# A change to a kernel

A Trainium2 kernel in Tile for eight cores. Each change is traced through the code before it is run; then its result is given, and at the end why.

## The inputs

From the reference program:

~~~python
D_MODEL = 1024
BATCH = 1
SEQ = 128
DEPTH = 1
DEC_BATCH = 1
DEC_SEQ = 2048
PAST_LEN = 128
GRID_W = 64
N_MIXERS = 2
HGRN_EXPAND = 128
HGRN_HEADS = D_MODEL // HGRN_EXPAND
HGRN_DK = HGRN_EXPAND
HGRN_DV = D_MODEL // HGRN_HEADS
CHUNK = 32
N_HGRN = (DEPTH + N_MIXERS - 1) // N_MIXERS
N_CONV = DEPTH // N_MIXERS
CONV_W = 3
D_FF = 2816
N_MOD = 6
EPS = 1e-6
kernel_name = "hybrid_hgrn2_shortconv_dit_step"
_drawn_inputs = setup_float32
def setup_float32(seed: int = 0) -> dict:
    key = jax.random.key(0)
    ks = jax.random.split(key, 22)
    hk = HGRN_HEADS * HGRN_DK
    hv = HGRN_HEADS * HGRN_DV
    def nrm(k, shape, scale):
        return jax.random.normal(k, shape, jnp.float32) * scale
    return {
        "x_prompt": nrm(ks[0], (BATCH, SEQ, D_MODEL), 1.0),
        "x_sample": nrm(ks[1], (DEC_BATCH, DEC_SEQ, D_MODEL), 1.0),
        "state_hgrn": nrm(ks[2], (DEC_BATCH, N_HGRN, 2, HGRN_HEADS, HGRN_DK, HGRN_DV), 0.5),
        "c": nrm(ks[3], (DEC_BATCH, D_MODEL), 1.0),
        "c_ctx": nrm(ks[4], (D_MODEL,), 1.0),
        "ada_w": nrm(ks[5], (DEPTH, D_MODEL, N_MOD * D_MODEL), 0.5 * D_MODEL ** -0.5),
        "ada_b": nrm(ks[6], (DEPTH, N_MOD * D_MODEL), 0.02),
        "norm_mix_w": 1.0 + nrm(ks[7], (DEPTH, D_MODEL), 0.05),
        "norm_ffn_w": 1.0 + nrm(ks[8], (DEPTH, D_MODEL), 0.05),
        "hgrn_w_in": nrm(ks[9], (N_HGRN, D_MODEL, 3 * hk + 2 * hv), D_MODEL ** -0.5),
        "hgrn_lower_bounds": nrm(ks[10], (2, N_HGRN + 1, hk), 0.1),
        "hgrn_gnorm_w": 1.0 + nrm(ks[11], (N_HGRN, HGRN_DV), 0.05),
        "hgrn_w_out": nrm(ks[12], (N_HGRN, hv, D_MODEL), hv ** -0.5),
        "sconv_w_in": nrm(ks[13], (N_CONV, D_MODEL, 3 * D_MODEL), D_MODEL ** -0.5),
        "sconv_conv_w": nrm(ks[14], (N_CONV, CONV_W, D_MODEL), CONV_W ** -0.5),
        "sconv_conv_b": nrm(ks[15], (N_CONV, D_MODEL), 0.01),
        "sconv_w_out": nrm(ks[16], (N_CONV, D_MODEL, D_MODEL), D_MODEL ** -0.5),
        "ffn_w_up": nrm(ks[17], (DEPTH, D_MODEL, 2 * D_FF), D_MODEL ** -0.5),
        "ffn_conv_w": nrm(ks[18], (DEPTH, CONV_W, D_FF), CONV_W ** -0.5),
        "ffn_conv_b": nrm(ks[19], (DEPTH, D_FF), 0.01),
        "ffn_w_down": nrm(ks[20], (DEPTH, D_FF, D_MODEL), D_FF ** -0.5),
        "final_norm_w": 1.0 + nrm(ks[21], (D_MODEL,), 0.05),
    }
def setup_float32(seed=0):
    import zlib
    import numpy as np
    out = dict(_drawn_inputs(seed))
    spreads = {}
    factors = {'state_hgrn': 8.0, 'norm_ffn_w': 4.145, 'hgrn_gnorm_w': 5.545, 'ffn_conv_b': 26.512}
    for name, (base, spread) in spreads.items():
        noise = np.random.default_rng([zlib.crc32(name.encode()), seed]).standard_normal(out[name].shape)
        drawn = base * np.exp(spread * noise) if base else spread * noise
        out[name] = __import__('jax').numpy.asarray(drawn.astype(out[name].dtype))
    for name, factor in factors.items():
        out[name] = (out[name] * factor).astype(out[name].dtype)
    return out
def setup_inputs():
    return {k: jnp.asarray(v).astype(jnp.bfloat16) for k, v in setup_float32(0).items()}
~~~

## The kernel

This version passes the check below.

~~~python
from contextlib import ExitStack
import numpy as np
import ml_dtypes
from concourse import mybir
import concourse.bass as bass
BF = mybir.dt.bfloat16
F32 = mybir.dt.float32
I16 = mybir.dt.int16
ALU = mybir.AluOpType
AF = mybir.ActivationFunctionType
EPS = 1e-6
GRP = [list(range(8))]
NPRE = 3
def input_shard_spec():
    eight = ("core_a", "core_b", "hbm")
    return {
        "state_hgrn": (None, None, None, eight, None, None),
        "hgrn_lower_bounds": (None, None, eight),
        "ada_w": (None, None, eight),
    }
def kernel(tc, ins, outs):
    nc = tc.nc
    out_p, out_s, out_st = outs
    ident_np = np.eye(128, dtype=np.float32).astype(ml_dtypes.bfloat16)
    s_i = np.arange(128)[:, None]
    t_i = np.arange(128)[None, :]
    m1 = np.stack([s_i <= t_i, s_i >= t_i], axis=1).astype(np.int16)
    mask_np = np.stack([m1, m1], axis=1)
    hm = np.ones((8, 128, 18), np.float32)
    hm[0, :, 0] = 0.0
    hm[7, :, 17] = 0.0
    ident_d = nc.inline_tensor(ident_np, name="ident_c")
    mask_d = nc.inline_tensor(mask_np, name="mask_c")
    hm_d = nc.inline_tensor(hm.astype(ml_dtypes.bfloat16), name="halo_c")
    def allgather(dst, src):
        with tc.collective(replica_groups=GRP, shared_outs=[dst], sems=1) as cc:
            (recv,) = cc.sems
            inc = cc.remote_dma_broadcast_einops(dst, src, remote_sem=recv, repeat="R p f -> S p R f")
            cc.wait_inc(recv, inc, acquire=[dst])
    def alltoall(dst, src):
        with tc.collective(replica_groups=GRP, shared_outs=[dst], sems=1) as cc:
            (recv,) = cc.sems
            inc = cc.remote_dma_broadcast_einops(dst, src, remote_sem=recv, rearrange="R p S f -> S p R f")
            cc.wait_inc(recv, inc, acquire=[dst])
    def after(inst, other):
        tc.add_manual_dep(
            inst.ins, other.ins.name,
            mybir.DependencyInfo(mybir.DependencyClass.Sync, mybir.DependencyReason.DATA), reason="load order")
    with ExitStack() as st:
        C = st.enter_context(tc.sbuf_pool(name="persist", bufs=1))
        F = st.enter_context(tc.sbuf_pool(name="ffn", bufs=2))
        PS = st.enter_context(tc.psum_pool(name="ps", bufs=1))
        def ps_pj(shape, name, dt=F32):
            return PS.tile(shape, dt, tag="pj", name=name, bufs=2)
        def ps_sc(shape, name, dt=F32):
            return PS.tile(shape, dt, tag="sc", name=name, bufs=2)
        ident = C.tile([128, 128], BF, name="ident")
        masks = C.tile([128, 2, 2, 128], I16, name="masks")
        hmask = C.tile([128, 18], BF, name="hmask")
        ones = C.tile([128, 128], BF, name="ones")
        zc = C.tile([128, 512], F32, name="zc")
        nhalf = C.tile([128, 4], F32, name="nhalf")
        vT = C.tile([128, 168], F32, name="vT")
        csT = C.tile([128, 16], BF, name="csT")
        mods = C.tile([128, 48, 2], F32, name="mods")
        lbc = C.tile([128, 6], F32, name="lbc")
        gws = C.tile([128, 1], F32, name="gws")
        A1 = C.tile([128, 8, 2], F32, name="A1")
        A2 = C.tile([128, 8, 2], F32, name="A2")
        xT = C.tile([128, 8, 2, 128], BF, name="xT")
        xTp = C.tile([128, 8, 18], BF, name="xTp")
        wo = C.tile([128, 8, 1024], BF, name="wo", tag="wo")
        wu_t = [C.tile([128, 8, 2, 256], BF, name=f"wu{i}") for i in range(NPRE)]
        oR = [C.tile([128, 8, 128], BF, name=f"oR{p}") for p in range(2)]
        oRp = C.tile([128, 8, 18], BF, name="oRp")
        NC_ = 280
        PC = 131
        SETS = [(0, 149), (149, 131)]
        x2 = C.tile([128, 8, NC_], F32, name="x2")
        h2 = C.tile([128, 8, NC_], BF, name="h2")
        act0 = C.tile([128, 22, 147], BF, name="act0")
        hS = [C.tile([128, 8, 8, 128], BF, name=f"hS{b}", tag=f"hS{b}") for b in range(2)]
        win = None
        w_up = ins["ffn_w_up"][0].rearrange("(k p) (h f) -> p k h f", p=128, h=2)
        w_dn = ins["ffn_w_down"][0].rearrange("(k p) d -> p k d", p=128)
        md = lambda j, s, m: mods[:, j * 8 + m, s:s + 1]
        P1 = ExitStack()
        pool = P1.enter_context(tc.sbuf_pool(name="ph1", bufs=1))
        win = pool.tile([128, 8, 5, 128], BF, name="win")
        hmp = pool.tile([128, 8, 128], BF, name="hmp")
        s0 = pool.tile([128, 2, 128], BF, name="s0")
        Sb = [pool.tile([128, 2, 2, 128], BF, name=f"Sb{i}") for i in range(2)]
        eb1 = [pool.tile([128, 512], F32, name=f"eb{d}") for d in range(2)]
        opp = pool.tile([128, 130], BF, name="opp")
        ffb = [[pool.tile([128, 516], F32, name=f"ff{d}{i}") for i in range(2)] for d in range(2)]
        hm_t = [pool.tile([128, 8, 128], BF, name=f"hm{b}", tag=f"hm{b}") for b in range(2)] + [hmp]
        for d in range(2):
            for i in range(2):
                nc.gpsimd.memset(ffb[d][i][:, 0:1], 1.0)
                nc.gpsimd.memset(ffb[d][i][:, 129:130], 1.0)
                nc.gpsimd.memset(ffb[d][i][:, 513:514], 1.0)
        for d in (1, 0):
            nc.gpsimd.memset(eb1[d][:], 0.0)
            nc.gpsimd.memset(eb1[d][:].rearrange("p (c t) -> p c t", t=64)[:, :, 31 + d], 1.0)
        for t in (Sb[0], opp, Sb[1]):
            nc.gpsimd.memset(t[:], 0.0)
        for t in (x2, h2):
            for c in (0, 149):
                nc.gpsimd.memset(t[:, :, c:c + 131:65], 0.0)
        P0 = ExitStack()
        su = P0.enter_context(tc.sbuf_pool(name="su", bufs=1))
        vA = su.tile([72, 128], BF, name="vA")
        vB = su.tile([109, 128], BF, name="vB")
        xb = [su.tile([128, 1024], BF, name=f"xb{b}") for b in range(3)]
        ada = su.tile([128, 8, 768], BF, name="ada")
        xs = ins["x_sample"][0]
        row = lambda ap: ap.rearrange("(k p) -> k p", p=128)
        nc.scalar.dma_start(out=ident[:], in_=ident_d[:, :])
        nc.sync.dma_start(out=vA[0:8, :], in_=row(ins["c"][0]))
        nc.sync.dma_start(out=vA[8:16, :], in_=row(ins["c_ctx"][:]))
        nc.scalar.dma_start(out=vA[16:24, :], in_=row(ins["norm_mix_w"][0]))
        nc.sync.dma_start(out=vA[24:72, :], in_=row(ins["ada_b"][0]))
        adav = ins["ada_w"][0].rearrange("(k p) f -> p k f", p=128)
        nc.sync.dma_start(out=ada[:, :, 0:384], in_=adav[:, :, 0:384])
        pid = nc.sync.partition_id()
        nc.sync.dma_start(out=xb[1][:], in_=xs[bass.ds(pid * 128 + 1024, 128), :])
        nc.sync.dma_start(out=ada[:, :, 384:768], in_=adav[:, :, 384:768])
        nc.sync.dma_start(out=xb[0][:], in_=xs[bass.ds(pid * 128, 128), :])
        nc.sync.dma_start(out=xb[2][:], in_=ins["x_prompt"][0])
        winv = ins["hgrn_w_in"][0].rearrange("(k p) (j f) -> p k j f", p=128, j=5)
        nc.sync.dma_start(out=s0[:], in_=ins["state_hgrn"][0, 0, :, 0].rearrange("d k v -> k d v"))
        wl = [nc.sync.dma_start(out=win[:, :, j, :], in_=winv[:, :, j, bass.ds(pid * 128, 128)]) for j in (2, 3, 1, 0, 4)]
        late = wl[2:]
        late.append(nc.sync.dma_start(out=masks[:], in_=mask_d[:, :, :, :]))
        late.append(nc.sync.dma_start(out=hmask[:], in_=hm_d[bass.ds(pid, 1), :, :].rearrange("o p f -> (o p) f")))
        nc.gpsimd.dma_start(out=vB[104:105, :], in_=ins["hgrn_gnorm_w"][:, :])
        nc.gpsimd.dma_start(out=vB[105:109, :], in_=ins["hgrn_lower_bounds"][:, :, :].rearrange("d l p -> (d l) p"))
        nc.gpsimd.dma_start(out=vB[0:8, :], in_=row(ins["norm_ffn_w"][0]))
        nc.gpsimd.dma_start(out=vB[8:16, :], in_=row(ins["final_norm_w"][:]))
        nc.gpsimd.dma_start(out=vB[16:82, :], in_=ins["ffn_conv_w"][0].rearrange("w (k p) -> (w k) p", p=128))
        nc.gpsimd.dma_start(out=vB[82:104, :], in_=row(ins["ffn_conv_b"][0]))
        xpp = su.tile([128, 8, 130], BF, name="xpp")
        nc.gpsimd.memset(xpp[:, :, 0:130:129], 0.0)
        mr = su.tile([128, 8, 12], F32, name="mr")
        flat = lambda t: t[:].rearrange("p r k t -> p r (k t)")
        cctx = tc.collective(replica_groups=GRP, shared_outs=[mr[:], flat(hS[1]), flat(hS[0])], sems=3)
        cc = cctx.__enter__()
        def gather(i, dst, src):
            inc = cc.remote_dma_broadcast_einops(dst, src, remote_sem=cc.sems[i], repeat="R p f -> S p R f")
            cc.wait_inc(cc.sems[i], inc, acquire=[dst])
        mf = tc.manual_schedule(engines={mybir.EngineType.PE, mybir.EngineType.Activation, mybir.EngineType.DVE, mybir.EngineType.Pool})
        mf.__enter__()
        nc.vector.memset(nhalf[:], -0.5)
        nc.vector.memset(ones[:], 1.0)
        wrm = su.tile([128, 1], F32, name="wrm")
        nc.scalar.activation(wrm[:], nhalf[:, 0:1], AF.Silu)
        nc.vector.memset(zc[:], 0.0)
        nc.vector.memset(zc[:].rearrange("p (c t) -> p c t", t=32)[:, :, 0], 1.0)
        ss = su.tile([128, 3], F32, name="ss")
        rs = [su.tile([128, 1], F32, name=f"rs{b}") for b in range(3)]
        xn = [su.tile([128, 1024], BF, name=f"xn{b}") for b in range(3)]
        scr = [su.tile([128, 1024], BF, name=f"scr{b}") for b in range(2)]
        px = {}
        def sumsq(b, eng):
            if eng is nc.vector:
                nc.vector.scalar_tensor_tensor(out=scr[0][:], in0=xb[b][:], scalar=1.0, in1=xb[b][:], op0=ALU.mult, op1=ALU.mult, accum_out=ss[:, b:b + 1])
            else:
                nc.scalar.activation(scr[1][:], xb[b][:], AF.Square, accum_out=ss[:, b:b + 1])
        def rstd(b):
            nc.vector.tensor_scalar(ss[:, b:b + 1], ss[:, b:b + 1], 1024.0 * EPS, None, ALU.add)
            nc.gpsimd.tensor_tensor(out=rs[b][:], in0=ss[:, b:b + 1], in1=nhalf[:, 0:1], op=ALU.pow)
        def norm(b):
            nc.vector.tensor_scalar(xn[b][:], xb[b][:], rs[b][:, 0:1], 32.0, ALU.mult, ALU.mult)
            f = ps_pj if b else (lambda sh, nm, dt: PS.tile(sh, dt, tag="po", name=nm, bufs=2))
            px[b] = [f([128, 5, 128], "pxv", BF), (f if b != 1 else ps_sc)([128, 3, 128], "pxa", BF)]
            for k in range(8):
                nc.tensor.transpose(px[b][k // 5][:, k % 5, :], xn[b][:, k * 128:(k + 1) * 128], ident[:])
        def modulate(b):
            s = 1 if b == 2 else 0
            for k in range(8):
                if k >= 5:
                    nc.scalar.activation(hm_t[b][:, k, :], px[b][1][:, k - 5, :], AF.Identity, scale=A1[:, k, s:s + 1], bias=md(0, s, k))
                else:
                    r = nc.vector.tensor_scalar(hm_t[b][:, k, :], px[b][0][:, k, :], A1[:, k, s:s + 1], md(0, s, k), ALU.mult, ALU.add)
            return r
        pt = PS.tile([128, 4, 128], BF, tag="kt", name="pt")
        nc.tensor.transpose(pt[:, 0, 0:72], vA[:, :], ident[0:72, 0:72])
        nc.scalar.activation(csT[:], pt[:, 0, 0:16], AF.Silu)
        nc.vector.tensor_copy(out=vT[:, 0:56], in_=pt[:, 0, 16:72])
        pm = PS.tile([128, 512], F32, tag="kv", name="pm")
        sumsq(1, nc.scalar)
        rstd(1)
        for j in range(6):
            for k in range(8):
                nc.tensor.matmul(pm[:, j * 2:j * 2 + 2], lhsT=ada[:, k, j * 128:(j + 1) * 128], rhs=csT[:, k::8],
                                 start=(k == 0), stop=(k == 7))
        norm(1)
        modm = su.tile([128, 12], F32, name="modm")
        mi = nc.vector.tensor_copy(out=modm[:], in_=pm[:, 0:12])
        for l in wl[:2]:
            after(l, mi)
        gather(0, mr[:], modm[:])
        sumsq(0, nc.scalar)
        sumsq(2, nc.vector)
        rstd(0)
        rstd(2)
        norm(0)
        norm(2)
        nmw, nfw, fnw = vT[:, 0:8], vT[:, 56:64], vT[:, 64:72]
        cw = lambda tap, i: vT[:, 72 + tap * 22 + i:72 + tap * 22 + i + 1]
        cb = lambda i: vT[:, 138 + i:138 + i + 1]
        nc.vector.tensor_tensor(out=mods[:], in0=mr[:].rearrange("p r (j s) -> p (r j) s", s=2),
                                in1=vT[:, 8:56].unsqueeze(2).broadcast_to([128, 48, 2]), op=ALU.add)
        nc.vector.scalar_tensor_tensor(out=A1[:], in0=mods[:, 8:16, :], scalar=1.0, in1=nmw.unsqueeze(2).broadcast_to([128, 8, 2]),
                                       op0=ALU.add, op1=ALU.mult)
        modulate(1)
        gather(1, flat(hS[1]), hm_t[1][:].rearrange("p k t -> p (k t)"))
        he = modulate(0)
        for l in late:
            after(l, he)
        gather(2, flat(hS[0]), hm_t[0][:].rearrange("p k t -> p (k t)"))
        nc.tensor.transpose(pt[:, 1, 0:109], vB[:, :], ident[0:109, 0:109])
        nc.vector.tensor_copy(out=vT[:, 56:165], in_=pt[:, 1, 0:109])
        ldf = su.tile([128, 2], F32, name="ldf")
        lv = vT[:, 161:165].rearrange("p (d l) -> p d l", d=2)
        nc.vector.tensor_tensor(out=ldf[:], in0=lv[:, :, 0], in1=lv[:, :, 1], op=ALU.subtract)
        nc.scalar.activation(ldf[:], ldf[:], AF.Tanh, scale=0.5)
        nc.vector.tensor_scalar(lbc[:, 0:2], ldf[:], -0.25, 0.25, ALU.mult, ALU.add)
        nc.vector.tensor_scalar(lbc[:, 2:4], ldf[:], 0.25, 0.75, ALU.mult, ALU.add)
        nc.vector.tensor_scalar(lbc[:, 4:6], ldf[:], 0.25, -0.25, ALU.mult, ALU.add)
        nc.vector.tensor_scalar(gws[:], vT[:, 160:161], float(np.sqrt(128.0)), None, ALU.mult)
        modulate(2)
        nc.vector.tensor_scalar(A2[:], mods[:, 32:40, :], 1.0, 32.0, ALU.add, ALU.mult)
        nc.vector.tensor_tensor(out=A2[:], in0=A2[:], in1=nfw.unsqueeze(2).broadcast_to([128, 8, 2]), op=ALU.mult)
        for b in range(3):
            pxr = ps_sc([128, 8, 128], "pxr", BF)
            for k in range(8):
                nc.tensor.transpose(pxr[:, k, :], xb[b][:, k * 128:(k + 1) * 128], ident[:])
            if b < 2:
                nc.scalar.copy(xT[:, :, b, :], pxr[:])
            else:
                nc.vector.tensor_copy(out=xpp[:, :, 1:129], in_=pxr[:])
        nc.sync.dma_start(out=xTp[:], in_=xpp[:, :, bass.ds(pid * 16, 18)])
        mf.__exit__(None, None, None)
        cctx.__exit__(None, None, None)
        P0.close()
        mp = P1.enter_context(tc.sbuf_pool(name="mix", bufs=1, reuse_waits="tile"))
        wk = P1.enter_context(tc.sbuf_pool(name="wk", bufs=2, reuse_waits="tile"))
        NT = [4, 4, 4, 4, 1]
        vv = [mp.tile([128, NT[i], 128], BF, name=f"vv{i}") for i in range(5)]
        kdb = [mp.tile([128, NT[i], 3, 64], BF, name=f"kdb{i}") for i in range(5)]
        ddb = [mp.tile([128, 8], F32, name=f"ddb{i}") for i in range(5)]
        Wb = [mp.tile([128, NT[i] * 128], F32, name=f"Wb{i}") for i in range(5)]
        Mb = [mp.tile([128, NT[i], 128], BF, name=f"Mb{i}") for i in range(5)]
        osend = [pool.tile([128, 8, 128], BF, name=f"os{p}", tag=f"hm{p}") for p in range(2)]
        ops = mp.tile([128, 8, 18], BF, name="ops")
        stf = mp.tile([128, 2, 128], BF, name="stf")
        cnt = {"S": 0, "f": [0, 0]}
        hfirst = {}
        def rhs_of(g):
            if g == 4:
                return lambda k: hmp[:, k, :]
            return lambda k: hS[g // 2][:, (g % 2) * 4:(g % 2) * 4 + 4, k, :]
        def stat_of(g):
            if g == 4:
                return lambda k, t: hmp[:, k, :]
            return lambda k, t: hS[g // 2][:, (g % 2) * 4 + t, k, :]
        def proj(g, j):
            n = NT[g] * 128
            rhs = rhs_of(g)
            ps = ps_pj([128, 512], "ps")
            for k in range(8):
                i = nc.tensor.matmul(ps[:, :n], lhsT=win[:, k, j, :], rhs=rhs(k), start=(k == 0), stop=(k == 7))
                hfirst.setdefault(g, i)
            return ps
        def inner(dd, d, nt):
            return dd[:, 1 - d:2 * nt:2].unsqueeze(2).broadcast_to([128, nt, 64])
        def gates(g, d, ps, w, kk):
            n = NT[g] * 128
            nch = 2 * NT[g]
            th = wk.tile([128, 512], F32, name="th", bufs=1)
            nc.scalar.activation(th[:, :n], ps[:, :n], AF.Tanh, scale=0.5)
            fp = ffb[d][cnt["f"][d] % 2]
            cnt["f"][d] += 1
            f = fp[:, 1:n + 1]
            if n < 512:
                nc.gpsimd.memset(fp[:, n + 1:n + 2], 1.0)
            nc.scalar.activation(f, th[:, :n], AF.Identity, scale=lbc[:, d:d + 1], bias=lbc[:, 2 + d:3 + d])
            kn = wk.tile([128, 512], F32, name="kn", bufs=1)
            nc.scalar.activation(kn[:, :n], th[:, :n], AF.Identity, scale=lbc[:, d:d + 1], bias=lbc[:, 4 + d:5 + d])
            if d == 0:
                nc.vector.tensor_tensor_scan(w, zc[:, :n], f, 1.0, ALU.max, ALU.mult)
            else:
                nc.vector.tensor_tensor_scan(w[:, ::-1], zc[:, :n], f[:, ::-1], 1.0, ALU.max, ALU.mult)
            wv = w.rearrange("p (c t) -> p c t", t=64)
            la = tiny.tile([128, 8], F32, name=f"la{d}")
            lb = tiny.tile([128, 8], F32, name=f"lb{d}")
            dd = tiny.tile([128, 8], F32, name=f"dd{d}") if d == 0 else ddb[g]
            rl = tiny.tile([128, 8], F32, name=f"rl{d}")
            ia, ib, half = (31, 63, slice(0, 32)) if d == 0 else (32, 0, slice(32, 64))
            nc.vector.tensor_copy(out=la[:, :nch], in_=wv[:, :, ia])
            nc.vector.tensor_copy(out=lb[:, :nch], in_=wv[:, :, ib])
            nc.vector.reciprocal(rl[:, :nch], la[:, :nch])
            e1 = eb1[d]
            nc.vector.reciprocal(e1[:, :n].rearrange("p (c t) -> p c t", t=64)[:, :, ib], wv[:, :, ib])
            nt = NT[g]
            D2 = tiny.tile([128, 4], F32, name=f"D2{d}")
            if d == 0:
                nc.vector.tensor_tensor(out=dd[:, 1:nch], in0=lb[:, 0:nch - 1], in1=la[:, 1:nch], op=ALU.mult)
                if nt > 1:
                    nc.vector.tensor_tensor(out=D2[:, 1:nt], in0=dd[:, 2:nch:2], in1=dd[:, 3:nch:2], op=ALU.mult)
            else:
                nc.vector.tensor_tensor(out=dd[:, 0:nch - 1], in0=lb[:, 1:nch], in1=la[:, 0:nch - 1], op=ALU.mult)
                if nt > 1:
                    nc.vector.tensor_tensor(out=D2[:, 0:nt - 1], in0=dd[:, 0:nch - 2:2], in1=dd[:, 1:nch - 2:2], op=ALU.mult)
            nc.gpsimd.tensor_tensor(out=wv[:, :, half], in0=wv[:, :, half],
                                    in1=rl[:, :nch].unsqueeze(2).broadcast_to([128, nch, 32]), op=ALU.mult)
            xk = wk.tile([128, 512], F32, name="xk", bufs=1)
            if d == 0:
                nc.vector.tensor_tensor_scan(xk[:, :n][:, ::-1], fp[:, 2:n + 2][:, ::-1], e1[:, :n][:, ::-1], 0.0, ALU.mult, ALU.max)
            else:
                nc.vector.tensor_tensor_scan(xk[:, :n], fp[:, 0:n], e1[:, :n], 0.0, ALU.mult, ALU.max)
            nc.gpsimd.tensor_tensor(out=kk[:, :, 0::2, :], in0=kn[:, :n].rearrange("p (t c s) -> p t c s", c=2, s=64),
                                    in1=xk[:, :n].rearrange("p (t c s) -> p t c s", c=2, s=64), op=ALU.mult)
            nc.vector.tensor_tensor(out=kk[:, :, 1, :], in0=kk[:, :, 2 * d, :], in1=inner(dd, d, nt), op=ALU.mult)
            return la, lb, dd, D2
        tiny = P1.enter_context(tc.sbuf_pool(name="tiny", bufs=4, reuse_waits="tile"))
        nst = P1.enter_context(tc.sbuf_pool(name="nst", bufs=3, reuse_waits="tile"))
        mst = P1.enter_context(tc.sbuf_pool(name="mst", bufs=6, reuse_waits="tile"))
        def keysT(g, d, kk):
            nt = NT[g]
            pk = PS.tile([128, 4, 128], BF, tag="kt", name="pk")
            for t in range(nt):
                nc.tensor.transpose(pk[:, t, :], kk[:, t, 1 - d:3 - d, :].rearrange("p c s -> p (c s)"), ident[:])
            kt = wk.tile([128, 4, 128], BF, name="kt")
            nc.scalar.copy(kt[:, :nt, :], pk[:, :nt, :])
            return kt
        def chain(g, d, kt, r, state, use):
            la, lb, dd, D2 = r
            nt = NT[g]
            ts = list(range(nt)) if d == 0 else list(range(nt - 1, -1, -1))
            kv = PS.tile([128, 4, 128], F32, tag="kv", name="kv")
            for t in ts:
                nc.tensor.matmul(kv[:, t, :], lhsT=kt[:, t, :], rhs=vv[g][:, t, :], start=True, stop=True)
            hp = tc.high_priority()
            hp.__enter__()
            for t in ts:
                c = 2 * t + d
                new = nst.tile([128, 128], F32, name=f"N{d}")
                if state is None:
                    nc.vector.tensor_copy(out=new[:], in_=kv[:, t, :])
                else:
                    src, dec0 = state
                    if t != ts[0]:
                        dec, D = dd[:, c:c + 1], D2[:, t:t + 1]
                    else:
                        if dec0 is None:
                            dec = la[:, c:c + 1]
                        else:
                            df = tiny.tile([128, 1], F32, name=f"df{d}")
                            nc.vector.tensor_tensor(out=df[:], in0=dec0, in1=la[:, c:c + 1], op=ALU.mult)
                            dec = df[:]
                        dg = tiny.tile([128, 1], F32, name=f"dg{d}")
                        nc.vector.tensor_tensor(out=dg[:], in0=dec, in1=dd[:, 2 * t + 1 - d:2 * t + 2 - d], op=ALU.mult)
                        D = dg[:]
                    use(t, src, dec)
                    nc.vector.scalar_tensor_tensor(out=new[:], in0=src, scalar=D, in1=kv[:, t, :], op0=ALU.mult, op1=ALU.add)
                state = (new[:], None)
            hp.__exit__(None, None, None)
            return (state[0], lb[:, 2 * nt - 1:2 * nt] if d == 0 else lb[:, 0:1])
        def gateA(g):
            return gates(g, 1, proj(g, 2), Wb[g][:], kdb[g])
        def valA(g):
            n = NT[g] * 128
            stat = stat_of(g)
            pv = ps_pj([128, 512], "pv")
            for t in range(NT[g]):
                for k in range(8):
                    nc.tensor.matmul(pv[:, t * 128:(t + 1) * 128], lhsT=stat(k, t), rhs=win[:, k, 3, :], start=(k == 0), stop=(k == 7))
            nc.scalar.activation(vv[g][:], pv[:, :n].rearrange("p (t e) -> p t e", e=128), AF.Copy, scale=-1.0)
        def chainA(g, r, kt, state):
            def use(t, src, dec):
                nc.scalar.activation(Mb[g][:, t, :], src, AF.Copy, scale=dec)
            return chain(g, 1, kt, r, state, use)
        def gateB(g):
            n = NT[g] * 128
            w = wk.tile([128, 512], F32, name="Wf")
            kk = wk.tile([128, 4, 3, 64], BF, name="kdf")[:, :NT[g]]
            r = gates(g, 0, proj(g, 1), w[:, :n], kk)
            return r, w, kk
        def queryB(g, gb):
            r, w, kk = gb
            nt = NT[g]
            n = nt * 128
            ps = proj(g, 0)
            qs = wk.tile([128, 512], BF, name="qs")
            nc.scalar.activation(qs[:, :n], ps[:, :n], AF.Silu)
            qq = []
            for d, W_, dd_ in ((1, Wb[g][:], ddb[g]), (0, w[:, :n], r[2])):
                q = wk.tile([128, 4, 3, 64], BF, name=f"q{d}")[:, :nt]
                v4 = lambda a: a.rearrange("p (t c s) -> p t c s", c=2, s=64)
                nc.gpsimd.tensor_tensor(out=q[:, :, 0::2, :], in0=v4(qs[:, :n]), in1=v4(W_), op=ALU.mult)
                nc.vector.tensor_tensor(out=q[:, :, 1, :], in0=q[:, :, 2 - 2 * d, :], in1=inner(dd_, d, nt), op=ALU.mult)
                qq.append(q)
            return qq
        def gateoutB(g):
            n = NT[g] * 128
            ps = proj(g, 4)
            sg = wk.tile([128, 512], BF, name="sg")
            nc.scalar.activation(sg[:, :n], ps[:, :n], AF.Silu)
            return sg
        def scoresB(g, gb, qq):
            r, w, kk = gb
            qb, qf = qq
            nt = NT[g]
            Ss = []
            for q in range(0, nt, 2):
                m = min(2, nt - q)
                sc = ps_sc([128, 2, 2, 128], "sc")
                for i in range(m):
                    t = q + i
                    for d, kx, qx in ((1, kdb[g], qb), (0, kk, qf)):
                        for c in range(2):
                            nc.tensor.matmul(sc[:, i, d, c * 64:c * 64 + 64], lhsT=two(kx, t, c), rhs=qx[:, t, 2 * c, :], start=True, stop=True)
                S = Sb[cnt["S"] % 2]
                cnt["S"] += 1
                nc.vector.copy_predicated(S[:, :m], masks[:, :m], sc[:, :m])
                Ss.append(S)
            return Ss
        def two(a, t, c):
            return a[:, t, c:c + 2, :].rearrange("p c s -> p (c s)")
        def intraB(g, gb, qq, Ss):
            r, w, kk = gb
            qb, qf = qq
            nt = NT[g]
            po = PS.tile([128, 512], F32, tag="po", name="po", bufs=2)
            for t in range(nt):
                for d in range(2):
                    nc.tensor.matmul(po[:, t * 128:(t + 1) * 128], lhsT=vv[g][:, t, :], rhs=Ss[t // 2][:, t % 2, d, :],
                                     start=(t == 0 and d == 0), stop=(nt == 1 and d == 1))
            if nt > 1:
                for t in range(nt):
                    nc.tensor.matmul(po[:, t * 128:(t + 1) * 128], lhsT=Mb[g][:, t, :], rhs=two(qb, t, 1), start=False, stop=False)
            return po
        def chainB(g, gb, qq, po, kt, state):
            r, w, kk = gb
            qb, qf = qq
            nt = NT[g]
            def use(t, src, dec):
                M = mst.tile([128, 128], BF, name="M")
                nc.scalar.activation(M[:], src, AF.Copy, scale=dec)
                nc.tensor.matmul(po[:, t * 128:(t + 1) * 128], lhsT=M[:], rhs=two(qf, t, 0), start=False, stop=(t == nt - 1))
            return chain(g, 0, kt, r, state, use)
        def post1(g, po, sg):
            nt = NT[g]
            n = nt * 128
            sq = wk.tile([128, 512], BF, name="osq", bufs=1)
            nc.scalar.activation(sq[:, :n], po[:, :n], AF.Square)
            pst = PS.tile([128, 4], F32, tag="kt", name="pst")
            for t in range(nt):
                nc.tensor.matmul(pst[:, t:t + 1], lhsT=sq[:, t * 128:(t + 1) * 128], rhs=ones[:, 0:1], start=True, stop=True)
            sst = tiny.tile([128, 4], F32, name="sst")
            nc.vector.tensor_scalar(sst[:, :nt], pst[:, :nt], 128.0 * EPS, None, ALU.add)
            rsb = tiny.tile([128, 4], BF, name="rsb")
            nc.gpsimd.tensor_tensor(out=rsb[:, :nt], in0=sst[:, :nt], in1=nhalf[:, :nt], op=ALU.pow)
            og = wk.tile([128, 512], BF, name="og", bufs=1)
            nc.vector.scalar_tensor_tensor(out=og[:, :n], in0=po[:, :n], scalar=gws[:, 0:1], in1=sg[:, :n], op0=ALU.mult, op1=ALU.mult)
            return og, rsb
        def post2(g, p1, dst):
            og, rsb = p1
            nt = NT[g]
            n = nt * 128
            pbc = ps_sc([128, 512], "pbc")
            for t in range(nt):
                nc.tensor.matmul(pbc[:, t * 128:(t + 1) * 128], lhsT=rsb[:, t:t + 1].broadcast_to([128, 128]), rhs=ident[:], start=True, stop=True)
            return nc.vector.tensor_tensor(out=dst, in0=og[:, :n], in1=pbc[:, :n], op=ALU.mult)
        def rows2(ap, p):
            c0 = 1 if p == 0 else 150
            return ap[:, c0:c0 + 130].rearrange("q (r t) -> q r t", t=65)[:, :, 0:64]
        def wout(p):
            src, n = ((oR[0], 128), (oR[1], 128), (oRp, 18))[p]
            first = None
            for hf in range(2):
                py = ps_pj([128, 4, 128], "py")
                for mm in range(4):
                    m = hf * 4 + mm
                    for k in range(8):
                        i = nc.tensor.matmul(py[:, mm, :n], lhsT=wo[:, k, m * 128:(m + 1) * 128], rhs=src[:, k, :], start=(k == 0), stop=(k == 7))
                        first = first or i
                    if p < 2:
                        nc.vector.scalar_tensor_tensor(out=rows2(x2[:, m], p), in0=py[:, mm, :].rearrange("q (r t) -> q r t", t=64),
                                                       scalar=md(2, 0, m), in1=xT[:, m, p, :].rearrange("q (r t) -> q r t", t=64),
                                                       op0=ALU.mult, op1=ALU.add)
                    else:
                        nc.vector.scalar_tensor_tensor(out=x2[:, m, PC:PC + 18], in0=py[:, mm, :n], scalar=md(2, 1, m),
                                                       in1=xTp[:, m, :], op0=ALU.mult, op1=ALU.add)
            return first
        def ln2(s):
            c0, n = SETS[s]
            sq2 = F.tile([128, 8, 149], BF, name="sq2", bufs=1)
            for m in range(8):
                nc.scalar.activation(sq2[:, m, :n], x2[:, m, c0:c0 + n], AF.Square)
            pms = ps_sc([128, 4], "pms")
            st2 = F.tile([128, 2], F32, name="st2")
            rb2 = F.tile([128, 2], BF, name="rb2")
            nc.vector.memset(st2[:], 1.0)
            cuts = [(0, 128), (128, n - 128)]
            for ci, (a, w) in enumerate(cuts):
                for m in range(8):
                    nc.tensor.matmul(pms[:w, ci:ci + 1], lhsT=sq2[:, m, a:a + w], rhs=ones[:, 0:1], start=(m == 0), stop=(m == 7))
                nc.vector.tensor_scalar(st2[:w, ci:ci + 1], pms[:w, ci:ci + 1], 1024.0 * EPS, None, ALU.add)
            nc.gpsimd.tensor_tensor(out=rb2[:], in0=st2[:], in1=nhalf[:, 0:2], op=ALU.pow)
            pbc = ps_sc([128, 149], "pbc2")
            for ci, (a, w) in enumerate(cuts):
                nc.tensor.matmul(pbc[:, a:a + w], lhsT=rb2[:w, ci:ci + 1].broadcast_to([w, 128]), rhs=ident[:w, :w], start=True, stop=True)
            for m in range(8):
                tm = F.tile([128, 149], F32, name="tm")
                nc.vector.tensor_tensor(out=tm[:, :n], in0=x2[:, m, c0:c0 + n], in1=pbc[:, :n], op=ALU.mult)
                r4 = lambda a, o: a[:, o:o + 130].rearrange("q (r t) -> q r t", t=65)[:, :, 0:64]
                nc.scalar.activation(rows2(h2[:, m], s), r4(tm, 1), AF.Identity, scale=A2[:, m, 0:1], bias=md(3, 0, m))
                if s == 0:
                    tp = F.tile([128, 18], F32, name="tp")
                    nc.vector.tensor_scalar(tp[:], tm[:, PC:PC + 18], A2[:, m, 1:2], md(3, 1, m), ALU.mult, ALU.add)
                    nc.vector.tensor_tensor(out=h2[:, m, PC:PC + 18], in0=tp[:], in1=hmask[:], op=ALU.mult)
        def up(i, s):
            c0, n = SETS[s]
            na = n - 2
            wt, o = wu_t[i // 2], (i % 2) * 128
            pag = (ps_pj, ps_sc)[i % 2]([128, 2, 256], "pag")
            for h in range(2):
                for k in range(8):
                    nc.tensor.matmul(pag[:, h, :n], lhsT=wt[:, k, h, o:o + 128], rhs=h2[:, k, c0:c0 + n], start=(k == 0), stop=(k == 7))
            t1 = F.tile([128, 147], F32, name="t1")
            nc.scalar.activation(t1[:, :na], pag[:, 0, 1:1 + na], AF.Identity, scale=cw(1, i), bias=cb(i))
            t2 = F.tile([128, 147], F32, name="t2")
            nc.vector.scalar_tensor_tensor(out=t2[:, :na], in0=pag[:, 0, 0:na], scalar=cw(0, i), in1=t1[:, :na], op0=ALU.mult, op1=ALU.add)
            t3 = F.tile([128, 147], F32, name="t3")
            nc.vector.scalar_tensor_tensor(out=t3[:, :na], in0=pag[:, 0, 2:2 + na], scalar=cw(2, i), in1=t2[:, :na], op0=ALU.mult, op1=ALU.add)
            sl = F.tile([128, 147], BF, name="sl")
            nc.scalar.activation(sl[:, :na], t3[:, :na], AF.Silu)
            nc.vector.tensor_tensor(out=act_t[s][:, i, 0:na], in0=sl[:, :na], in1=pag[:, 1, 1:1 + na], op=ALU.mult)
        def final(xw, sq, c0, nt, dst_tag, dst_dram, ptag):
            pss = PS.tile([128, 1], F32, tag="po", name="pss", bufs=2)
            for m in range(8):
                nc.tensor.matmul(pss[:nt, 0:1], lhsT=sq[:, m, c0:c0 + nt], rhs=ones[:, 0:1], start=(m == 0), stop=(m == 7))
            pty = PS.tile([128, 8, 128], BF, tag=ptag, name="pty")
            for m in range(8):
                nc.tensor.transpose(pty[:nt, m, :], xw[:, m, c0:c0 + nt], ident[:])
            st3 = F.tile([128, 1], F32, name="st3")
            rs = F.tile([128, 1], F32, name="rs3")
            nc.vector.tensor_scalar(st3[:nt], pss[:nt, 0:1], 1024.0 * EPS, None, ALU.add)
            nc.gpsimd.tensor_tensor(out=rs[:nt], in0=st3[:nt], in1=nhalf[:nt, 0:1], op=ALU.pow)
            y = D.tile([128, 1024], BF, name="y", bufs=1)
            nc.vector.tensor_scalar(y[:nt], pty[:nt].rearrange("t m d -> t (m d)"), rs[:nt, 0:1], 32.0, ALU.mult, ALU.mult)
            ga = C.tile([128, 8, 1024], BF, name="ga", tag=dst_tag)
            allgather(ga[:nt], y[:nt])
            nc.sync.dma_start(out=dst_dram, in_=ga[:nt])
        def down0():
            xw = D.tile([128, 8, 144], BF, name="xw", bufs=2)
            sq = D.tile([128, 8, 144], BF, name="sq3", bufs=2)
            for m in range(8):
                pd = ps_sc([128, 147], "pd")
                for i in range(22):
                    nc.tensor.matmul(pd[:], lhsT=wd[i // 2][:, i % 2, m * 128:(m + 1) * 128], rhs=act_t[0][:, i, :], start=(i == 0), stop=(i == 21))
                x3 = F.tile([128, 144], F32, name="x3")
                nc.vector.scalar_tensor_tensor(out=x3[:, 0:128].rearrange("q (r t) -> q r t", t=64),
                                               in0=pd[:, 0:130].rearrange("q (r t) -> q r t", t=65)[:, :, 0:64], scalar=md(5, 0, m),
                                               in1=rows2(x2[:, m], 0), op0=ALU.mult, op1=ALU.add)
                nc.vector.scalar_tensor_tensor(out=x3[:, 128:144], in0=pd[:, 131:147], scalar=md(5, 1, m),
                                               in1=x2[:, m, PC + 1:PC + 17], op0=ALU.mult, op1=ALU.add)
                nc.scalar.activation(sq[:, m, :], x3[:], AF.Square)
                nc.scalar.activation(xw[:, m, :], x3[:], AF.Copy, scale=fnw[:, m:m + 1])
            final(xw, sq, 128, 16, "wo", out_p[0].rearrange("(r t) d -> t r d", r=8), "kt")
            final(xw, sq, 0, 128, "wo", out_s[0, 0:1024, :].rearrange("(r t) d -> t r d", r=8), "kv")
        def down1(r):
            xw = D.tile([128, 8, 144], BF, name="xw", bufs=2)
            sq = D.tile([128, 8, 144], BF, name="sq3", bufs=2)
            for m in range(8):
                pd = ps_sc([128, 147], "pd")
                for i in range(22):
                    nc.tensor.matmul(pd[:, 0:64], lhsT=wd[i // 2][:, i % 2, m * 128:(m + 1) * 128], rhs=act_t[1][:, i, r * 65:r * 65 + 64],
                                     start=(i == 0), stop=(i == 21))
                x3 = F.tile([128, 144], F32, name="x3")
                nc.vector.scalar_tensor_tensor(out=x3[:, 0:64], in0=pd[:, 0:64], scalar=md(5, 0, m),
                                               in1=x2[:, m, 150 + 65 * r:214 + 65 * r], op0=ALU.mult, op1=ALU.add)
                nc.scalar.activation(sq[:, m, 0:64], x3[:, 0:64], AF.Square)
                nc.scalar.activation(xw[:, m, 0:64], x3[:, 0:64], AF.Copy, scale=fnw[:, m:m + 1])
            final(xw, sq, 0, 64, f"hS{r}",
                  out_s[0, 1024:2048, :].rearrange("(c r t) d -> r t c d", r=2, t=64)[r], ("kt", "kv")[r])
        def load_wu(t, i):
            r = []
            for h in range(2):
                r.append(nc.sync.dma_start(out=t[:, :, h, :], in_=w_up[:, :, h, i * 256:(i + 1) * 256]))
            return r
        a4 = gateA(4)
        valA(4)
        a = gateA(3)
        kt = keysT(4, 1, kdb[4])
        sb4 = chainA(4, a4, kt, None)
        valA(3)
        sb = (s0[:, 1, :], None)
        for g in (3, 2, 1, 0):
            if g:
                an = gateA(g - 1)
            else:
                bn = gateB(0)
            kt = keysT(g, 1, kdb[g])
            if g == 2:
                b4 = gateB(4)
            if g == 1:
                q4 = queryB(4, b4)
                sg4 = gateoutB(4)
            if g == 0:
                p14 = post1(4, po4, sg4)
            if g:
                valA(g - 1)
            else:
                qn = queryB(0, bn)
            sb = chainA(g, a, kt, sb)
            a = an
            if g == 1:
                ld = [nc.sync.dma_start(out=wo[:], in_=ins["hgrn_w_out"][0].rearrange("(k p) d -> p k d", p=128))]
                for i in range(NPRE):
                    ld += load_wu(wu_t[i], i)
                for l in ld:
                    after(l, hfirst[1])
                Ss4 = scoresB(4, b4, q4)
                po4 = intraB(4, b4, q4, Ss4)
                kt = keysT(4, 0, b4[2])
                sf4 = chainB(4, b4, q4, po4, kt, None)
        post2(4, p14, opp[:, 1:129])
        for d, e in ((0, sf4), (1, sb4)):
            nc.scalar.activation(stf[:, d, :], e[0], AF.Copy, scale=e[1])
        for r in range(8):
            nc.gpsimd.tensor_copy(out=ops[:, r, :], in_=opp[:, r * 16:r * 16 + 18])
        alltoall(oRp[:], ops[:])
        stg = mp.tile([128, 8, 256], BF, name="stg")
        allgather(stg[:], stf[:].rearrange("p d v -> p (d v)"))
        for d in range(2):
            nc.sync.dma_start(out=out_st[0, 0, d].rearrange("h k v -> k h v"), in_=stg[:, :, d * 128:(d + 1) * 128])
        sgn = gateoutB(0)
        sf = (s0[:, 0, :], None)
        def load_pair(b, i):
            t = C.tile([128, 2, 8, 2, 256], BF, name=f"wuh{b}", tag=f"hS{b}")
            for q in range(2):
                load_wu(t[:, q], i + q)
                wu_t.append(t[:, q])
        def finish(g, p1):
            post2(g, p1, osend[g // 2][:, (g % 2) * 4:(g % 2) * 4 + 4, :].rearrange("p r t -> p (r t)"))
            if g % 2 == 1:
                alltoall(oR[g // 2][:], osend[g // 2][:])
                load_pair(g // 2, NPRE + 2 * (g // 2))
        p1 = None
        for g in range(4):
            b, q, sg = bn, qn, sgn
            if g < 3:
                bn = gateB(g + 1)
            else:
                wout(2)
            Ss = scoresB(g, b, q)
            if p1:
                finish(g - 1, p1)
            if g < 3:
                qn = queryB(g + 1, bn)
            else:
                wout(0)
            po = intraB(g, b, q, Ss)
            kt = keysT(g, 0, b[2])
            if g < 3:
                sgn = gateoutB(g + 1)
            else:
                ln2(0)
            sf = chainB(g, b, q, po, kt, sf)
            p1 = post1(g, po, sg)
        finish(3, p1)
        act_t = [act0, None]
        NE = 7
        for i in range(2):
            up(i, 0)
        w1 = wout(1)
        for i in range(2, NE):
            up(i, 0)
        ln2(1)
        P1.close()
        D = st.enter_context(tc.sbuf_pool(name="ph2", bufs=1, reuse_waits="tile"))
        for i in range(NPRE + 4, 11):
            t = D.tile([128, 8, 2, 256], BF, name=f"wu{i}")
            for ld in load_wu(t, i):
                after(ld, w1)
            wu_t.append(t[:])
        wd = []
        for i in range(11):
            t = D.tile([128, 2, 1024], BF, name=f"wd{i}")
            ld = nc.sync.dma_start(out=t[:], in_=w_dn[:, 2 * i:2 * i + 2, :])
            after(ld, w1)
            wd.append(t)
        act_t[1] = D.tile([128, 22, 129], BF, name="act1")
        for i in range(NE, 22):
            up(i, 0)
        down0()
        for i in range(22):
            up(i, 1)
        down1(0)
        down1(1)
~~~

## The check

Each version is built for the chip and then run in the instruction-level simulator with its race detector on. The run must end, and the outputs must be finite and agree with the reference within bounds. A version can fail by a data race, a semaphore race, a deadlock, NaN or inf, wrong values, a read of memory that it has not written, or a refusal by the build. The simulator fills memory that was never written with NaN and refuses most reads of bytes that still belong to an earlier tile. Tile gives a tile its slot at its first write; tiles of one tag take their slots in the order in which the code first writes them, while other ready work may be reordered; a deadlock over slots is found when the kernel is built.

## Change 1, to the kernel above

~~~diff
--- before.py
+++ after.py
@@ -139,7 +139,7 @@
         nc.gpsimd.dma_start(out=vB[8:16, :], in_=row(ins["final_norm_w"][:]))
         nc.gpsimd.dma_start(out=vB[16:82, :], in_=ins["ffn_conv_w"][0].rearrange("w (k p) -> (w k) p", p=128))
         nc.gpsimd.dma_start(out=vB[82:104, :], in_=row(ins["ffn_conv_b"][0]))
-        xpp = su.tile([128, 8, 130], BF, name="xpp")
+        xpp = pool.tile([128, 8, 130], BF, name="xpp")
         nc.gpsimd.memset(xpp[:, :, 0:130:129], 0.0)
         mr = su.tile([128, 8, 12], F32, name="mr")
         flat = lambda t: t[:].rearrange("p r k t -> p r (k t)")
~~~

### Trace

1. The diff has one hunk. `xpp = su.tile([128, 8, 130], BF, name="xpp")` becomes `xpp = pool.tile(...)`. Shape, dtype and name stay. The tile moves from `su`, closed by `P0.close()`, to `ph1` (bufs=1), closed by `P1.close()`. Its default tag `xpp` is new in `ph1`. No PSUM bank or semaphore is named.

2. Who writes and reads `xpp`? `nc.gpsimd.memset(xpp[:, :, 0:130:129], 0.0)` writes columns 0 and 129. The copy at b = 2, `xpp[:, :, 1:129]`, writes columns 1 to 128. The reader is `xpp[:, :, bass.ds(pid * 16, 18)]`: pid 0 takes columns 0..17, pid 3 takes 48..65, pid 7 takes 112..129. Every byte read is written under this name first. This closes.

3. Does the new lifetime expose a race? Both writers and the DMA use the same tile, so Tile's dependency tracking still orders them. Its bytes stay reserved longer than before, and Tile still makes any later tile on them wait for the DMA's read. No tag in `ph1` is called `xpp`, so no slot is shared. No deadlock over slots follows from it.

4. Is there room? The tile is 8 * 130 * 2 = 2080 bytes per partition (65 * 32). It formerly gave way to `mix`, `wk`, `tiny`, `nst` and `mst`; now it stands beside them. The sum is in bytes per partition, each tile rounded to 32.

5. `persist`: ident 256, masks 1024, hmask 64, ones 256, zc 2048, nhalf 32, vT 672, csT 32, mods 384, lbc 32, gws 32, A1 and A2 128 make 4960. xT 4096, xTp 288, wo 16384, three wu 24576, oR 4096, oRp 288, x2 8960, h2 4480, act0 6496, hS 32768 bring 107392. `ga` and `wuh` share tags of equal size, 16384.

6. `ffn`: sq2 2400, st2 64, rb2 64, tm 1216, tp 192, t1 to t3 3648, sl 640, x3 1152, st3 and rs3 128 make 9504. The running total is 116896.

7. `ph1` before the change: win 10240, hmp 2048, s0 512, Sb 2048, eb 4096, opp 288, ffb 4 * 2080 = 8320, hm0 and hm1 4096 make 31648. `osend` reuses tags hm0 and hm1. The running total is 148544.

8. `mix`: vv 4352, kdb 6528, ddb 160, Wb 8704, Mb 4352, ops 288, stf 512, stg 4096 make 28992, reaching 177536. `wk`: th, kn, xk 6144, kt 2048, Wf 4096, kdf 3072, qs 2048, q1 and q0 6144, sg 2048, osq and og 2048 make 27648, reaching 205184.

9. `tiny` with four buffers has 15 tags of 32 bytes: la, lb, rl, D2, df, dg in two directions, dd0, sst, rsb. That is 15 * 128 = 1920. `nst` is 2 * 3 * 512 = 3072 and `mst` 6 * 256 = 1536. The old total is 211712.

10. The Trainium skill's SBUF page gives 224 KiB active less 16 KiB of descriptor scratch, about 208 KiB, or 212992 bytes. The old version has 1280 left. The new total is 213792, which is 800 too many.

11. Does this sum depend on the rounding? Unrounded, about 1412 bytes come off and the new total would be near 212380, which fits. The 32-byte padding per partition therefore decides, and it is Tile's rule for SBUF.

12. Can the late `ffn` tiles be left out during the mixer? Pool `F` is open throughout, with its tags and buffers set, and `ln2(0)` already writes some of them before `P1.close()`. As a cross-check on the budget, `ph2` holds wu 32768, wd 45056, act1 5696, y 2048, xw 4608, sq3 4608 = 94784; with 116896 that is 211680. Both phases sit just under 212992, which fits pools reserved whole against that limit.

13. The set-up phase does not grow: `su` loses 2080 bytes and `ph1` gains them. Only the mixer phase overflows.

14. The data flow is sound; the only fault found is space. The mixer's pools exceed the partition by about 800 bytes, which an allocation during the build would meet before any instruction runs. The residual doubt is the exact usable limit and padding. The forecast is a refusal for lack of space.

Verdict before the run: the build refuses it (chance of passing: 14 in 100).

### Result

The version was refused by the build.

~~~text
ValueError: Not enough space for pool "mst" with 1.5 kb per partition, max_allocated=0 in MemoryType.SB. There was 0.5625 kb per partition left
Pool allocated at kernel.py:384
~~~

## Trying a fix

Step 10 found it: beside `xpp` in `ph1` the mixer pools overflow. The message's `mst` needs 1.5 kb (1536 bytes) and 0.5625 kb (576) is left, so 960 bytes are missing against step 10's 800. Two `M` slots need 512 bytes and leave `xpp` where the change put it.

~~~diff
--- before.py
+++ after.py
@@ -327,5 +327,5 @@
         tiny = P1.enter_context(tc.sbuf_pool(name="tiny", bufs=4, reuse_waits="tile"))
         nst = P1.enter_context(tc.sbuf_pool(name="nst", bufs=3, reuse_waits="tile"))
-        mst = P1.enter_context(tc.sbuf_pool(name="mst", bufs=6, reuse_waits="tile"))
+        mst = P1.enter_context(tc.sbuf_pool(name="mst", bufs=2, reuse_waits="tile"))
         def keysT(g, d, kk):
             nt = NT[g]
~~~

`mst` falls to 2 * 256 = 512 bytes, 64 below the reported remainder, and no later pool opens before `P1.close()`. Each `M` is written by one activation and read by the matmul traced directly after it, so a third `M` waits only for an earlier matmul that needs nothing later. Values stay the same. A slot deadlock through reordering, or space counted differently, is a small remaining risk. Chance of passing: 93 in 100.

The patched version passed the check.

The run confirms that the kernel builds with `xpp` in `ph1` and passes the check; the patched version was not run on a chip. The patch cures the fault for the check, at the price of four of the six `M` slots, so at most two `M` tiles can be held at once. It does not show where the 160 bytes between step 10's shortfall and the true one go. Elsewhere, a tag shared in `ph1` with a later tile such as `Wb[0]` could also save room; no run tested that.

## Why change 1 failed

The rule is the builder's, as its message shows: a pool that exceeds the partition space left is refused, and the build stops there. Before the change, `P0.close()` freed the bytes of `xpp` before `mix`, `wk`, `tiny`, `nst` and `mst` opened. That early release protected them: without the 2080 bytes, `mst` with six buffers fits with 1120 to spare.

On a chip. The build refuses this version, so no program exists and nothing reaches a chip.

The trace in hindsight. The forecast of a refusal was right. Steps 4 to 10 decided it: the mixer pools summed with the extra 2080 bytes. Every pool sum recounts as printed, and 212256 bytes stand before `mst`. Step 10's "1280 left" and "800 too many" are false: with the remainder that the build reported, the ceiling is 212832, 160 below 212992, so the first kernel had 1120 left and the change is 960 too many. Step 14's "about 800 bytes" repeats this. What takes the 160 bytes is not printed. Step 11 rightly says that padding decides. One remainder cannot fix both limit and padding, so step 14's doubt stays open for those 160 bytes. The patched version needs 212768 bytes by the same sum, 64 below that ceiling, and its pass agrees with it.

To carry over. When a tile moves from a pool that closes early to one that stays open longer, add up in padded bytes every pool that stands open together after the old pool closes, those opened earlier included, and leave a few hundred bytes of doubt around the stated 208 KiB.
